# A change to a kernel

A Trainium2 kernel in raw Bass. Each change is traced through the code before it is run; then its result is given, and at the end why.

## The inputs

From the reference program:

~~~python
D_MODEL = 1024
BATCH = 1
SEQ = 256
DEPTH = 1
DEC_BATCH = 8
DEC_SEQ = 1
PAST_LEN = 1024
PAGE_SIZE = 128
SSM_EXPAND = 2
D_INNER = SSM_EXPAND * D_MODEL
SSM_HEAD_DIM = 64
SSM_HEADS = D_INNER // SSM_HEAD_DIM
SSM_GROUPS = 4
SSM_HEADS_PER_GROUP = SSM_HEADS // SSM_GROUPS
D_STATE = 128
CONV_WIDTH = 4
CONV_DIM = D_INNER + 2 * SSM_GROUPS * D_STATE
SSD_CHUNK = 128
ATTN_HEAD_DIM = 64
HEADS_PER_DIL_GROUP = 4
DIL_GROUPS = ((128, 1), (512, 4), (2048, 16))
N_ATTN_HEADS = HEADS_PER_DIL_GROUP * len(DIL_GROUPS)
ATTN_WIDTH = N_ATTN_HEADS * ATTN_HEAD_DIM
ATTN_OUT_WIDTH = HEADS_PER_DIL_GROUP * ATTN_HEAD_DIM
PROJ_SIZES = (D_INNER, CONV_DIM, SSM_HEADS, ATTN_WIDTH, ATTN_WIDTH, ATTN_WIDTH, D_MODEL, D_MODEL)
D_IN_PROJ = D_INNER + CONV_DIM + SSM_HEADS + 3 * ATTN_WIDTH + 2 * D_MODEL
N_EXPERTS = 32
TOP_K = 4
D_FF = D_MODEL
SWIGLU_LIMIT = 7.0
SWIGLU_ALPHA = 1.702
MOE_BLOCK = 128
ALPHA = (2.0 * DEPTH) ** 0.25
BETA = (8.0 * DEPTH) ** -0.25
~~~

The reference program's inputs, by name, type and shape:

~~~text
x_prompt: float32 [1, 256, 1024]
x_sample: float32 [8, 1, 1024]
state_ssm: float32 [1, 8, 32, 64, 128]
state_conv: float32 [1, 8, 3, 3072]
cache_kv_w128: float32 [1, 8, 128, 2, 4, 64]
cache_kv_w512: float32 [1, 8, 512, 2, 4, 64]
cache_kv_w2048: float32 [1, 8, 2048, 2, 4, 64]
w_in: float32 [1, 1024, 9504]
conv_w: float32 [1, 4, 3072]
conv_b: float32 [1, 3072]
dt_bias: float32 [1, 32]
a_log: float32 [1, 32]
d_skip: float32 [1, 32]
ssm_norm_g: float32 [1, 2048]
w_out_ssm: float32 [1, 2048, 1024]
w_out_attn: float32 [1, 256, 1024]
w_out: float32 [1, 1024, 1024]
ln1_g: float32 [1, 1024]
ln1_b: float32 [1, 1024]
w_router: float32 [1, 1024, 32]
b_router: float32 [1, 32]
w_gate_up: float32 [1, 32, 1024, 2048]
b_gate_up: float32 [1, 32, 2048]
w_down: float32 [1, 32, 1024, 1024]
b_down: float32 [1, 32, 1024]
ln2_g: float32 [1, 1024]
ln2_b: float32 [1, 1024]
~~~

## The kernel

This version passes the check below. Parts that the changes do not touch are left out, as marked.

~~~python
from contextlib import ExitStack
import numpy as np
import concourse.bass as bass
from concourse import mybir
F32 = mybir.dt.float32
F32R = mybir.dt.float32r
I32 = mybir.dt.int32
U32 = mybir.dt.uint32
ALU = mybir.AluOpType
ACT = mybir.ActivationFunctionType
X = mybir.AxisListType.X
P = 128
D = 1024
KT = D // P
TP, TS = 256, 8
T = TP + TS
# ... lines 17 to 20 left out
ZT, XT, QT, GT = 16, 24, 18, 16
# ... lines 22 to 24 left out
NT = 74
DT_COL = INNER + CONV_DIM
NH, DH, HG = 12, 64, 4
# ... lines 28 to 36 left out
BLK = 64
MAX_OV = 16
MAX_BLK = NE + MAX_OV
CH = 2048
RING = 5
HL = 4
N_PROJ = 37
N_SSM, N_ATT, N_OUT = 8, 1, 4
# ... lines 45 to 51 left out
NQ, QW = 4, 32
def bc(ap, shape):
    return ap.broadcast_to(shape)
def build(nc, x_prompt, x_sample, state_ssm, state_conv, cache_kv_w128, cache_kv_w512, cache_kv_w2048, w_in,
# ... lines 56 to 64 left out
    def S(name):
        if name not in sems:
            sems[name] = keep.enter_context(nc.semaphore(name))
        return sems[name]
    class Chain:
        def __init__(self, eng, name):
            self.eng, self.sem, self.n = eng, S(name), 0
        def then(self, ins):
            self.n = self.n + 1
            ins.then_inc(self.sem, 1)
            self.eng.wait_ge(self.sem, self.n)
    with keep:
# ... lines 77 to 79 left out
        bank = [psum[:, i, :] for i in range(8)]
# ... lines 81 to 92 left out
        def reached(name):
            s, names = next((s, names) for s, names in STAGES.items() if name in names)
            return S(s), names.index(name) + 1
# ... lines 96 to 104 left out
        with ExitStack() as raw:
            wlow = sb(raw, "wlow", [P, RING, CH], F32R)
        wnat = sb(keep, "wnat", [P, RING, CH])
# ... lines 108 to 115 left out
        def place(words, name, shape, dt=F32):
            with ExitStack() as spot:
                if words:
                    sb(spot, name + "_gap", [P, words])
                return sb(spot, name, shape, dt)
        SM, XB = 0, 912
        QK = XB + XT * T
        ZA = QK + QT * T
        SA = ZA + ZT * T
        XX = SA + 7680
# ... lines 126 to 138 left out
        gates = place(SA, "gates", [P, GT, T])
# ... lines 140 to 143 left out
        x_tok = place(ZA, "x_tok", [P, 3, D])
# ... lines 145 to 149 left out
        rows = place(SA, "rows", [29, CONV_DIM])
        dts = place(SA + 3072, "dts", [HEADS, 8, T])
        bgu_rows = place(SA + 5184, "bgu_rows", [P, 4, P])
        gn_rows = place(SA + 7232, "gn_rows", [ZT, P])
        ctmp = place(HA + 4096, "ctmp", [P, 3, 2, T])
        acb = place(SA, "acb", [P, 3, HPG, P])
        xdt = place(SA + 3072, "xdt", [P, 2, 512])
        xw = place(SA + 4096, "xw", [P, 2, 512])
        btok = place(SA + 5120, "btok", [P, 2, P])
        cbm = place(SA + 5376, "cbm", [P, 2, P])
        ctile = place(SA + 5632, "ctile", [P, HPG, P])
        s0 = place(SA + 6656, "s0", [P, 512])
        hT = place(SA + 7168, "hT", [P, 512])
# ... lines 163 to 174 left out
        rel = place(XB + 4992, "rel", [P, 3 * P])
        ast = place(XB + 5376, "ast", [P, 8, 2, NH])
        pT = place(XB + 5568, "pT", [P, 2, 3 * P])
        reli = bias[:, 0, :].bitcast(I32)
        relb = bias[:, 1, :].bitcast(I32)
        pa = place(HA + 4096, "pa", [P, NH, 3 * P])
        keys01 = place(HA, "keys01", [P, 2, TS, 256])
        vsel2 = place(HA, "vsel2", [P, TS, 256])
        qk = place(QK, "qk", [P, 2, 3, 256])
        pj = place(QK + 1536, "pj", [P, TS, 3, QW])
        sown = place(QK + 2304, "sown", [P, 2, 256])
        own_head = place(QK + 2816, "own_head", [P, NQ])
        own_token = place(QK + 2824, "own_token", [P, NQ])
        qkvs = place(SA + 4224, "qkvs", [TS, QT, P])
        qsplit = place(SA + 4224, "qsplit", [P, 768], F32R)
        oT = place(SA + 6528, "oT", [P, 2, T])
        sst = place(SA + 7056, "sst", [TS, 8, NH])
        stok = place(SA + 7152, "stok", [P, NH, TS])
        sback = place(SA + 7344, "sback", [TS, P])
# ... lines 194 to 199 stand in the diff
        wmx = place(XX, "wmx", [P, 2, CH])
        wmh = place(XX + 2 * CH, "wmh", [P, 4, CH])
        lns = place(XX + 6 * CH, "lns", [QW + TS, 2, 512])
        bdn = place(XX + 6 * CH, "bdn", [P, D])[BLK:BLK + NE, :]
        moe = ExitStack()
        xres = sb(moe, "xres", [P, 3, D])
        lnp = sb(moe, "lnp", [P, 2, D])
        fifth_a = sb(moe, "fifth_a", [P, CH])
        sb(moe, "moe_gap", [P, QK - 6144 - D])
        x1 = sb(moe, "x1", [P, 3, D])
        lg = sb(moe, "lg", [P, 3, NE])
        wr = sb(moe, "wr", [P, KT, NE])
        br = sb(moe, "br", [P, NE])
        lncol = sb(moe, "lncol", [P, KT])
        bw = sb(moe, "bw", [P, NE])
        mx = sb(moe, "mx", [P, 3, 8])
        ix = sb(moe, "ix", [P, 3, 8], U32)
        ixf = sb(moe, "ixf", [P, 3, 8])
        gate = sb(moe, "gate", [P, 3, TOPK])
# ... lines 219 to 231 left out
        with ExitStack() as behind:
            gtok = sb(behind, "gtok", [P, TP])
# ... lines 234 to 259 left out
        part_cols = (slice(0, P), slice(P + TS, T), slice(P, P + TS))
        moe.close()
        hturn = place(0, "hturn", [P, 2 * 2 * KT * QW])
        hb = place(D, "hb", [P, 2 * 2 * KT * QW])
        orow_last = place(D, "orow_last", [P, 512])
        gtok_last = place(D + 512, "gtok_last", [P, TP])
        gsam_last = place(D + 512 + TP, "gsam_last", [P, BLK])
        sg = place(2 * D, "sg", [P, 2, KT * QW])
        hst = place(2 * D + 512, "hst", [P, KT, 2, QW])
# ... lines 269 to 274 left out
        def raw_ready(eng, n):
            eng.wait_ge(S(f"raw_landed{n % RING}"), 16 * (n // RING + 1))
        def native_slot(i):
            return (i + 2) % RING
        def native_ready(eng, i):
            eng.wait_ge(S(f"native_landed{native_slot(i)}"), 16 * (i // RING + 1))
        def half_of(ring, m):
            return ring[:, (m // 2) % RING, :].rearrange("p (k n) -> p k n", k=KT)[:, :, (m % 2) * P:(m % 2) * P + P]
        def high_of(m):
            return wh[:, m % HL, :].rearrange("p (k n) -> p k n", k=KT)
        def w_in_col(u):
            if u < 4:
                return 2 * INNER + 256 * u
            if u < 12:
                return INNER + 256 * (u - 4)
            if u < 20:
                return 256 * (u - 12)
            return DT_COL + HEADS + 256 * (u - 20)
        def conv_tile(f):
            return 16 + f if f < X0 else f - X0
        a_scratch = nc.dram_tensor("a_scratch", (HEADS, TP), F32, kind="Internal").ap()
        x_scratch = nc.dram_tensor("x_scratch", (ZT, P, TS), F32, kind="Internal").ap()
        y_scratch = nc.dram_tensor("y_scratch", (ZT, P, TS), F32, kind="Internal").ap()
        def by_pool(m):
# ... lines 299 to 304 stand in the diff
        def in_halves(m):
            return m % PLACES in SPLIT_PLACES
        def moe_half(m, a_):
            if m % PLACES == SPLIT_PLACES[0]:
                return (fifth_a, fifth_b)[a_][:, :]
            if m % PLACES == SPLIT_PLACES[1]:
                return (wnat[:, 4, :], spare[:, 2, :])[a_]
            return moe_slot(m)[:, a_, :]
        def moe_sem(m):
            return S(f"moe_in{m % PLACES}")
        def moe_landed(eng, m, rep=0):
            parts = 2 if in_halves(m) else 1
            eng.wait_ge(moe_sem(m), 16 * parts * (m // PLACES + 1) + 16 * parts * rep)
        def first_chunk(b):
            return PAIR * b - 2
        def gate_up_done(eng, b):
            eng.wait_ge(S("chunk_used"), GU_CH if isinstance(b, int) and b == 0 else PAIR * b + 2)
        block = keep.enter_context(nc.Block())
        @block.sync
        def _(sp):
# ... lines 325 to 359 left out
            for u in range(N_PROJ):
# ... lines 361 to 394 left out
                elif u == 17:
                    with nc.allow_non_contiguous_dma(reason="eight tokens"):
                        sp.wait_ge(S("conv_done"), 12)
                        sp.dma_start(by_feature(x_scratch), xbc[:, X0:X0 + ZT, TP:T]).then_inc(S("xs_out"), 16)
# ... lines 399 to 411 left out
            def native(i):
# ... lines 413 to 416 left out
                dst = wnat[:, native_slot(i), :]
                if i < N_SSM:
                    pair, half = divmod(i, 2)
                    dst = dst.rearrange("p (k c) -> p k c", k=KT)
                    src = w_out_ssm[0, half * D:half * D + D, pair * 256:pair * 256 + 256].rearrange("(k p) c -> p k c", p=P)
                elif i == N_SSM:
                    dst = dst.rearrange("p (a c) -> p a c", a=2)
                    src = w_out_attn[0].rearrange("(a p) c -> p a c", p=P)
                else:
                    r = 256 * (i - N_SSM - N_ATT)
                    dst = dst.rearrange("p (a c) -> p a c", a=2)
                    src = w_out[0, r:r + 256, :].rearrange("(a p) c -> p a c", p=P)
                sp.dma_start(dst, src).then_inc(S(f"native_landed{native_slot(i)}"), 16)
# ... lines 430 to 435 left out
            for gi, (w, _) in enumerate(DIL):
                for kv in range(2):
# ... lines 438 to 441 left out
                    else:
                        sp.dma_start(prompt_kv[gi][0, 0, w - TP:w, kv].rearrange("(t p) h e -> p t (h e)", p=P),
# ... lines 444 to 446 left out
            for i in range(RING, N_SSM + N_ATT + N_OUT):
                native(i)
                move_cache(next(pieces))
                if i < N_SSM:
                    move_cache(next(pieces))
            def gate_up(m, e, j):
                rows_ = wgu[bass.ds(e, 1), j * 256:(j + 1) * 256, :]
                if in_halves(m):
                    for a_ in range(2):
                        sp.dma_start(moe_half(m, a_), rows_.rearrange("e (p a) n -> p (e a) n", a=2)[:, a_, :]).then_inc(
                            moe_sem(m), 16)
                else:
                    sp.dma_start(moe_slot(m).rearrange("p a n -> p (a n)"), rows_.rearrange(
                        "e (p a) n -> p (e a n)", a=2)).then_inc(moe_sem(m), 16)
            def down(m, e, j):
                rows_ = wdn[bass.ds(e, 1), j * 512:(j + 1) * 512, :]
                if in_halves(m):
                    for a_ in range(2):
                        sp.dma_start(moe_half(m, a_).rearrange("p (a n) -> p a n", a=2), rows_.rearrange(
                            "e (p a) n -> p (e a) n", a=4)[:, 2 * a_:2 * a_ + 2, :]).then_inc(moe_sem(m), 16)
                else:
                    sp.dma_start(moe_slot(m).rearrange("p a n -> p (a n)"), rows_.rearrange(
# ... lines 469 to 471 left out
            for m in range(10):
                if m == 4:
                    for piece in pieces:
                        move_cache(piece)
                    sp.wait_ge(S("native_used"), N_SSM)
                elif m == 5:
                    sp.wait_ge(S("branch_b"), KT // 2)
                    sp.wait_ge(S("native_used"), N_SSM + 1)
                elif m == 6:
                    sp.wait_ge(S("native_used"), N_SSM + 3)
                elif m == 7:
                    sp.wait_ge(S("mix_psum"), 3)
# ... lines 484 to 516 left out
            for a_ in range(2):
                sp.dma_start(moe_half(m, a_).rearrange("p (a n) -> p a n", a=2), wdn[bass.ds(last, 1), 0:512, :].rearrange(
                    "e (p a) n -> p (e a) n", a=4)[:, 2 * a_:2 * a_ + 2, :]).then_inc(moe_sem(m + a_), 16)
            sp.wait_ge(S("chunk_used"), m + 2 - PLACES)
            quarter = moe_slot(m + 1).rearrange("p a (c n) -> p (a c) n", c=2)
            for i, c in enumerate((slice(0, 2), slice(2, 3), slice(3, 4))):
                sp.dma_start(quarter[:, c, :], wdn[bass.ds(last, 1), 512:1024, :].rearrange(
                    "e (p a) n -> p (e a) n", a=4)[:, c, :]).then_inc(S(f"moe_last{i}"), 16)
            for t in range(2):
                for half in range(2):
                    cols = slice(512 * half, 512 * half + 512)
                    sp.wait_ge(S("y_ready"), 2 * t + half + 1)
                    sp.dma_start(y_prompt[0, t * P:(t + 1) * P, cols], x1[:, t, cols]).then_inc(S("y_out"), 16)
            sp.wait_ge(S("y_out"), 64)
        @block.gpsimd
        def _(pool):
# ... lines 533 to 555 left out
            def low(m):
                if by_pool(m):
                    pool.wait_ge(S("high_done"), m + 1)
                    g.tensor_tensor(half_of(wlow, m), half_of(wraw, m), high_of(m).bitcast(F32),
                                    ALU.subtract).then_inc(S("low_pool"), 1)
# ... lines 561 to 595 left out
            for gi, (w, _) in enumerate(DIL):
                if w > TP:
                    dst = prompt_kv[gi][0, 0, 0:w - TP].rearrange("(p a) t h e -> p a (t h e)", p=P)
                    g.dma_start(dst, bc(zero[:, :].unsqueeze(1), [P, (w - TP) // P, 512])).then_inc(
                        S("zeros_out"), 16)
            pool.wait_ge(S("native_used"), N_SSM)
            g.memset(blkbase[:, :], 0.0).then_inc(S("pool_z"), 1)
            g.tensor_tensor(strict[:, :], later[:, :], ident[:, :], ALU.subtract).then_inc(S("ecol_ready"), 1)
# ... lines 604 to 616 left out
            def row_in_block(n, e):
                g.tensor_tensor(sl[:, :], slot[:, :, bass.ds(e, 1)].rearrange("p t e -> p (t e)"),
                                bc(blkbase[:, 0:1], [P, 3]), ALU.subtract).then_inc(S("sl_ready"), 1)
# ... lines 620 to 645 left out
        def _(act):
            a = nc.scalar
            own = Chain(act, "act_chain")
            for k in range(KT):
                act.wait_ge(S("xT_psum"), k + 1)
                a.activation(xh[:, k, :], bank[(k + 4) % 8][:, 0:T], ACT.Copy).then_inc(S("xh_done"), 1)
            def high(m):
# ... lines 653 to 655 left out
                a.activation(high_of(m), half_of(wraw, m), ACT.Copy).then_inc(S("high_done"), 1)
            raw_ready(act, 0)
            a.activation(high_of(0)[:, 0:4, :], half_of(wraw, 0)[:, 0:4, :], ACT.Copy).then_inc(S("high_done"), 1)
            for m in range(1, HL):
                high(m)
                if m == 1:
                    act.wait_ge(S("wdt_in"), 16)
                    a.activation(wdt_h[:, :, :], wdt[:, :, :], ACT.Copy).then_inc(stage("wdt_high"), 1)
            act.wait_ge(*reached("params_psum"))
            for i in range(2):
                a.activation(cs[:, 12 * i:12 * i + 12, 0:29], bank[i][:, 0:12 * 32].rearrange(
                    "p (f c) -> p f c", c=32)[:, :, 0:29], ACT.Copy).then_inc(S("params_ready"), 1)
            a.activation(gn[:, :], bank[3][:, 0:ZT], ACT.Copy).then_inc(S("params_ready"), 1)
            def slot(m):
                act.wait_ge(S("tile_done"), m + 1)
                out = bank[6 + m % 2][:, 0:T]
                if m < XT:
# ... lines 673 to 677 left out
                    a.activation(xbc[:, m, :], out, ACT.Copy)
# ... lines 679 to 682 left out
                elif m < G_AT:
                    a.activation(qkv[:, m - Q_AT, :], out, ACT.Copy).then_inc(S("bank_free"), 1)
                else:
                    a.activation(gates[:, m - G_AT, :], out, ACT.Sigmoid).then_inc(S("bank_free"), 1)
                if m + HL < NT:
# ... lines 688 to 691 left out
            for u in range(XT // 2):
# ... lines 693 to 700 left out
                if u == 1:
                    act.wait_ge(*reached("acum_ready"))
                    a.activation(dts[:, 4, 0:TP], dts[:, 4, 0:TP], ACT.Exp, scale=-1.0).then_inc(S("dt_exp"), 1)
                    a.activation(hcol[:, 4:5], acum[:, 1, P - 1:P], ACT.Exp).then_inc(S("dt_exp"), 1)
                    a.activation(dts[:, 7, 8:16], dts[:, 3, TP:T], ACT.Exp).then_inc(S("dt_exp"), 1)
                    act.dma_start(a_scratch, acum[:, :, :].rearrange("h c l -> h (c l)")).then_inc(S("a_out"), 16)
                if u == 3:
                    act.wait_ge(*reached("dt_psum"))
                    a.activation(dtok[:, :, :], bank[0][:, 0:6 * HEADS].rearrange("p (a h) -> p a h", a=6),
                                 ACT.Copy).then_inc(S("dtok_ready"), 1)
                    a.activation(feat[:, :], bank[1][:, 0:32], ACT.Copy).then_inc(S("dtok_ready"), 1)
                    a.activation(dec1[:, :], bank[2][:, 0:HEADS], ACT.Copy).then_inc(S("dtok_ready"), 1)
# ... lines 713 to 718 left out
            def ssd_prepare(it):
# ... lines 720 to 723 left out
                a.activation(btok[:, it % 2, :], bank[1][:, 0:P], ACT.Copy).then_inc(S("btok_ready"), 1)
# ... lines 725 to 736 left out
            def first_state(gi):
# ... lines 738 to 741 left out
                a.activation(s0[:, :], bank[5], ACT.Copy).then_inc(S("s0_ready"), 1)
            def state_out(gi):
                act.wait_ge(S("hturn_psum"), gi + 1)
                a.activation(hT[:, :], bank[5], ACT.Copy).then_inc(S("hout_ready"), 1)
# ... lines 746 to 750 left out
            a.activation(bcrow[:, :], bank[3][:, 0:2 * P], ACT.Copy).then_inc(S("bcrow_ready"), 1)
# ... lines 752 to 811 left out
            for t in range(2):
                act.wait_ge(S("kv_psum"), t + 1)
                a.activation(kvtok[:, t, :, :], psum[:, 3 * t:3 * t + 3, :].rearrange("p b (f c) -> p (b f) c", c=P),
                             ACT.Copy).then_inc(S("kvtok_ready"), 1)
# ... lines 816 to 822 left out
            a.activation(qkvs[:, 0:16, :], psum[0:TS, 0:4, :].rearrange("p b (f c) -> p (b f) c", c=P),
                         ACT.Copy).then_inc(S("qkvs_ready"), 1)
            a.activation(qkvs[:, 16:18, :], bank[0][QW:QW + TS, 0:2 * P].rearrange("p (f c) -> p f c", c=P),
                         ACT.Copy).then_inc(S("qkvs_ready"), 1)
            act.wait_ge(S("rel_ready"), 5)
            a.activation(qsplit[BLK:BLK + TS, :], psum[0:TS, 0:2, :].rearrange("p b c -> p (b c)")[:, 0:768],
                         ACT.Copy).then_inc(stage("qhi_done"), 1)
# ... lines 830 to 842 left out
            def scaled(n):
                hg, gi = divmod(n, 3)
                h = gi * HG + hg
                a.activation(pa[:, h, 0:P], pa[:, h, 0:P], ACT.Copy, scale=ast[:, 7, 0, h:h + 1]).then_inc(
# ... lines 847 to 849 left out
            for n in range(NH):
# ... lines 851 to 858 left out
                a.activation(pT[:, n % 2, :], bank[n % 2][:, 0:3 * P], ACT.Copy).then_inc(S("pT_ready"), 1)
            act.wait_ge(*reached("sarg_ready"))
            a.activation(ss[:, :, :], ss[:, :, :], ACT.Exp).then_inc(stage("sexp_done"), 1)
            act.wait_ge(*reached("ssum_ready"))
            a.activation(sst[:, 3, :], sst[:, 2, :], ACT.Ln).then_inc(stage("sln_done"), 1)
            act.wait_ge(*reached("sdiff_ready"))
            a.activation(sst[:, 5, :], sst[:, 5, :], ACT.Exp).then_inc(stage("sw_done"), 1)
            act.wait_ge(*reached("pj_psum"))
            act.wait_ge(*reached("pj_clear"))
            for gi, (_, d) in enumerate(DIL):
                n = min(P, PAST // d)
                a.activation(pj[0:n, :, gi, 0:HG].rearrange("p b h -> p h b"),
                             bank[0][0:n, 32 * gi:32 * gi + 32].rearrange("p (h b) -> p h b", b=TS),
                             ACT.Copy).then_inc(S("pj_ready"), 1)
            act.wait_ge(S("oT_ready"), 3)
            act.wait_ge(S("kv_out"), 16 * 12)
            act.dma_start(xres[:, 0:2, :], x_prompt[0].rearrange("(t p) d -> p t d", p=P)).then_inc(S("xres_in"), 16)
            act.dma_start(xres[0:TS, 2, :], x_sample.rearrange("b s d -> (b s) d")).then_inc(S("xres_in"), 16)
            act.dma_start(lnp[:, 0, :], ln1_g.broadcast_to([P, D])).then_inc(S("xres_in"), 16)
            act.dma_start(lnp[:, 1, :], ln1_b.broadcast_to([P, D])).then_inc(S("xres_in"), 16)
            act.dma_start(bdn[:, :], b_down[0]).then_inc(S("router_in"), 16)
            def deviation(t, nth, r=None):
# ... lines 881 to 886 stand in the diff
            a.activation(x1T[2][:, :, :], bank[5][:, 0:KT * TS].rearrange("p (k i) -> p k i", k=KT), ACT.Copy).then_inc(
                S("x1T_ready"), 1)
            act.wait_ge(S("x1T_psum"), 2)
            a.activation(x1T[0][:, :, :], psum[:, 6:8, :].rearrange("p b (k i) -> p (b k) i", i=P), ACT.Copy).then_inc(
                S("x1T_ready"), 1)
            act.wait_ge(*reached("lpart0_psum"))
            a.activation(lpart[:, 0:P + TS], bank[4][:, 0:P + TS], ACT.Copy).then_inc(S("lpart_ready"), 1)
            deviation(1, 2)
            for half in range(2):
                act.wait_ge(S("x1T_psum"), 3 + half)
                a.activation(x1T[1][:, 4 * half:4 * half + 4, :], bank[half].rearrange("p (k i) -> p k i", i=P),
                             ACT.Copy).then_inc(S("x1T_ready"), 1)
            act.wait_ge(*reached("lpart1_psum"))
            a.activation(lpart[:, P + TS:T], bank[2][:, 0:P], ACT.Copy).then_inc(S("lpart_ready"), 1)
            act.wait_ge(*reached("gdiff_ready"))
            a.activation(gate[:, :, :], gate[:, :, :], ACT.Exp).then_inc(stage("gexp_done"), 1)
            act.wait_ge(S("x1_done"), 6)
            act.dma_start(lnp[:, 0, :], ln2_g.broadcast_to([P, D])).then_inc(S("ln2_in"), 16)
            act.dma_start(lnp[:, 1, :], ln2_b.broadcast_to([P, D])).then_inc(S("ln2_in"), 16)
# ... lines 906 to 910 left out
            a.activation(gmT[:, :], bank[3][BLK:BLK + NE, 0:T], ACT.Copy).then_inc(stage("gmT_ready"), 1)
            act.wait_ge(*reached("rank_psum"))
            a.activation(strict[:, :], ident[:, :], ACT.Copy, scale=ALPHA).then_inc(stage("eye_ready"), 1)
# ... lines 914 to 920 left out
            def expert_rows(b):
                act.wait_ge(S("chunk_used"), PAIR * b + 10)
                a.activation(orow[:, :], bank[2], ACT.Copy).then_inc(S("orow_ready"), 1)
            def gate_rows(b, at=2, tok=gtok, sam=gsam):
                act.wait_ge(S("gt_done"), b + 1)
                a.activation(tok[:, :], bank[at][:, 0:TP], ACT.Copy)
                a.activation(sam[0:BLK, 0:TS], bank[at][0:BLK, TP:T], ACT.Copy)
                a.activation(sam[BLK:P, QW:QW + TS], bank[at][BLK:P, TP:T], ACT.Copy).then_inc(S("gt_ready"), 1)
# ... lines 929 to 940 left out
            a.activation(orow_last[:, :], bank[0], ACT.Copy).then_inc(S("orow_ready"), 1)
            st, both = lnst[:, 1, :], psum[:, 5:7, :].rearrange("p h n -> p (h n)")
            act.wait_ge(S("sums_done"), 2)
            own.then(a.activation(hturn[:, :], both, ACT.Copy, accum_out=st[:, 0:1]))
            own.then(a.activation(st[:, 12:13], st[:, 0:1], ACT.Copy, scale=-1.0 / D))
            deviation(0, 3)
            own.then(a.activation(hturn[:, :], both, ACT.Square, bias=st[:, 12:13], accum_out=st[:, 1:2]))
            own.then(a.activation(st[:, 14:15], st[:, 1:2], ACT.Copy, scale=1.0 / D, bias=EPS))
            a.activation(st[:, 14:15], st[:, 14:15], ACT.Sqrt).then_inc(S("std_done"), 1)
            act.wait_ge(*reached("yst_ready"))
            a.activation(lnst[QW:QW + TS, 2, 6:12], lnst[0:TS, 2, 0:6], ACT.Copy)
            a.activation(lnst[0:TS, 2, 6:12], lnst[QW:QW + TS, 2, 0:6], ACT.Copy).then_inc(stage("yswap_ready"), 1)
# ... lines 953 to 959 left out
        def _(dve):
            v = nc.vector
            own = Chain(dve, "dve_chain")
            for k in range(KT):
                dve.wait_ge(S("xh_done"), k + 1)
                v.tensor_tensor(xl[:, k, :], bank[(k + 4) % 8][:, 0:T], xh[:, k, :].bitcast(F32), ALU.subtract).then_inc(
                    S("xl_done"), 1)
            def low(m):
                if by_pool(m):
                    return
                dve.wait_ge(S("high_done"), m + 1)
                v.tensor_tensor(half_of(wlow, m), half_of(wraw, m), high_of(m).bitcast(F32), ALU.subtract).then_inc(
                    S("low_done"), 1)
            raw_ready(dve, 0)
            own.then(v.tensor_copy(high_of(0)[:, 4:8, :], half_of(wraw, 0)[:, 4:8, :]))
            dve.wait_ge(S("high_done"), 1)
            for ks in (slice(0, 4), slice(4, 8)):
                v.tensor_tensor(half_of(wlow, 0)[:, ks, :], half_of(wraw, 0)[:, ks, :],
                                high_of(0)[:, ks, :].bitcast(F32), ALU.subtract).then_inc(
                                    *((stage("low_half"), 1) if ks.start == 0 else (S("low_done"), 1)))
            low(1)
            dve.wait_ge(*reached("wdt_high"))
            v.tensor_tensor(wdt_l[:, :, :], wdt[:, :, :], wdt_h[:, :, :].bitcast(F32), ALU.subtract).then_inc(
# ... lines 983 to 1004 left out
            for c in range(2):
                last = v.tensor_scalar(dts[:, 4, c * P:(c + 1) * P], acum[:, c, :], acum[:, c, P - 1:P], None,
                                       ALU.subtract)
            last.then_inc(stage("acum_ready"), 1)
            v.tensor_copy(dts[:, 7, 0:8], dts[:, 2, TP:T]).then_inc(S("dt_ready"), 1)
# ... lines 1010 to 1014 left out
            v.tensor_tensor(dts[:, 5, 0:TP], dts[:, 4, 0:TP], dts[:, 2, 0:TP], ALU.mult).then_inc(S("dt_ready"), 1)
# ... lines 1016 to 1018 left out
            def convolve(u):
# ... lines 1020 to 1022 left out
                for m in range(1, CW):
                    for k in range(2):
                        t = ctmp[:, u % 3, k, :]
                        last = v.scalar_tensor_tensor(out=t[:, m:TP], in0=xbc[:, 2 * u + k, 0:TP - m],
                                                      scalar=cs[:, f + k, 3 - m:4 - m], in1=t[:, m:TP], op0=ALU.mult,
# ... lines 1028 to 1030 left out
                t = ctmp[:, u % 3, :, TP:T]
# ... lines 1032 to 1045 left out
            xs_ = xbc[:, X0:X0 + ZT, TP:T]
# ... lines 1047 to 1049 left out
            def ssd_prepare(it):
                gi, c = divmod(it, 2)
                heads = slice(gi * HPG, (gi + 1) * HPG)
# ... lines 1053 to 1068 left out
            def ssd_finish(it):
                gi, c = divmod(it, 2)
                cols = slice(c * P, (c + 1) * P)
# ... lines 1072 to 1075 left out
                for f in range(4):
                    x = xbc[:, X0 + 4 * gi + f, cols]
# ... lines 1078 to 1134 left out
            for i in range(ZT // 2):
                if i == 4:
# ... lines 1137 to 1139 left out
                    v.tensor_tensor(zz[:, :, TP:T], zz[:, :, TP:T], xs_, ALU.mult).then_inc(S("yz_ready"), 1)
                if i in (2, 5):
                    low(64 + i // 5)
                z = zz[:, 2 * i:2 * i + 2, 0:TP]
                last = v.tensor_tensor(z, z, xbc[:, X0 + 2 * i:X0 + 2 * i + 2, 0:TP], ALU.mult)
# ... lines 1145 to 1180 left out
            def gated_a(pair):
                dve.wait_ge(S("native_used"), 2 * pair + 2)
                if pair == 0:
                    dve.wait_ge(S("bank_free"), NT)
                ga = gates[:, 2 * pair:2 * pair + 2, :]
                v.tensor_tensor(ga, psum[:, 6:8, 0:T], ga, ALU.mult).then_inc(S("a_read"), 1)
            for h in range(NH):
                if h == 6:
                    dve.wait_ge(*reached("qhi_done"))
                    v.tensor_tensor(qsplit[BLK + QW:BLK + QW + TS, :],
                                    psum[0:TS, 0:2, :].rearrange("p b c -> p (b c)")[:, 0:768],
                                    qsplit[BLK:BLK + TS, :].bitcast(F32), ALU.subtract).then_inc(stage("qlo_ready"), 1)
# ... lines 1193 to 1205 left out
            def merge_weights(st, n, dims, ready):
# ... lines 1207 to 1213 left out
                for gi in range(3):
                    last = v.tensor_tensor(st(5, gi), lse[gi], st(4, 0), ALU.subtract)
# ... lines 1216 to 1274 left out
            v.tensor_tensor(ss[:, :, :], ss[:, :, :], bc(sst[:, 0, :].unsqueeze(2), [TS, NH, P + 1]),
                            ALU.subtract).then_inc(stage("sarg_ready"), 1)
# ... lines 1277 to 1295 left out
            v.tensor_tensor(sown[:, :, :].rearrange("p r (h e) -> p r h e", e=DH),
                            bank[5].rearrange("p (r h e) -> p r h e", r=2, e=DH),
                            bc(own_head[:, :].unsqueeze(1).unsqueeze(3), [P, 2, HG, DH]), ALU.mult).then_inc(
                S("sown_ready"), 1)
            dve.wait_ge(*reached("so_psum"))
            v.tensor_copy(oT[:, :, TP:T], bank[4][:, 0:2 * TS].rearrange("p (f b) -> p f b", b=TS)).then_inc(
                S("oT_ready"), 1)
            gated_a(3)
            for pair in range(KT // 2):
                dve.wait_ge(S("branch_b"), pair + 1)
                if pair == 0:
                    dve.wait_ge(S("router_w"), 48)
                    v.tensor_tensor(bw[:, :], bank[0][:, 288:288 + NE], br[:, :], ALU.add).then_inc(S("bw_ready"), 1)
                gb = gates[:, KT + 2 * pair:KT + 2 * pair + 2, :]
                own.then(v.tensor_tensor(gb, psum[:, 2 * pair:2 * pair + 2, 0:T], gb, ALU.mult))
                dve.wait_ge(S("a_read"), pair + 1)
                ga = gates[:, 2 * pair:2 * pair + 2, :]
                v.tensor_tensor(ga, ga, gb, ALU.add).then_inc(S("merge_done"), 1)
            def statistics(t, nth):
                r = P if t < 2 else TS
# ... lines 1316 to 1321 stand in the diff
            own.then(v.memset(ixf[:], -1.0))
            v.memset(mx[:], 0.0)
            v.memset(cnt[:, 3, :], 1.0)
            own.then(v.memset(gsum[:], 1.0))
            own.then(v.tensor_reduce(fold[:, :], ident[:, :].rearrange("p (q e) -> p e q", e=NE), X, ALU.add))
            dve.wait_ge(S("xres_in"), 64)
            dve.wait_ge(S("ecol_ready"), 7)
            dve.wait_ge(S("bw_ready"), 1)
            def centred(nth, t):
                r = P if t < 2 else TS
                st = lnst[0:r, t, :]
                dve.wait_ge(S("mix_psum"), nth + 1)
                if t == 2:
                    for q in range(NQ):
                        cols = slice(256 * q, 256 * q + 256)
                        last = v.scalar_tensor_tensor(out=x1[0:r, t, cols], in0=xres[0:r, t, cols], scalar=ALPHA,
                                                      in1=bank[4][QW * q:QW * q + TS, 0:256], op0=ALU.mult, op1=ALU.add)
                    own.then(last)
                for half in range(2):
                    cols = slice(512 * half, 512 * half + 512)
                    if t < 2:
                        own.then(v.scalar_tensor_tensor(out=x1[0:r, t, cols], in0=xres[0:r, t, cols], scalar=ALPHA,
                                                        in1=bank[2 * t + half], op0=ALU.mult, op1=ALU.add))
                    last = v.bn_stats(st[:, 6 * half:6 * half + 6], x1[0:r, t, cols])
                own.then(last)
                statistics(t, nth)
                for half in range(2):
                    cols = slice(512 * half, 512 * half + 512)
                    xs_ = x1[0:r, t, cols]
                    v.scalar_tensor_tensor(out=xs_, in0=xs_, scalar=st[:, 12:13], in1=lnp[0:r, 0, cols],
                                           op0=ALU.subtract, op1=ALU.mult).then_inc(S("x1_rows"), 1)
# ... lines 1353 to 1357 left out
            def normed(t, turned):
                r = P if t < 2 else TS
                for half in range(2):
                    dve.wait_ge(S("x1T_psum"), turned + half if t == 1 else turned)
                    cols = slice(512 * half, 512 * half + 512)
                    xs_ = x1[0:r, t, cols]
                    v.scalar_tensor_tensor(out=xs_, in0=xs_, scalar=lnst[0:r, t, 14:15], in1=lnp[0:r, 1, cols],
# ... lines 1365 to 1367 left out
                r = P if t < 2 else TS
                own.then(v.scalar_tensor_tensor(out=lg[0:r, t, :], in0=logits[t], scalar=lnst[0:r, t, 14:15],
                                                in1=bw[0:r, :], op0=ALU.mult, op1=ALU.add))
                own.then(v.max(mx[0:r, t, :], lg[0:r, t, :]))
                own.then(v.max_index(ix[0:r, t, :], mx[0:r, t, :], lg[0:r, t, :]))
                own.then(v.tensor_copy(ixf[0:r, t, :], ix[0:r, t, :]))
            def chosen(lo, hi):
                n = hi - lo
                own.then(v.tensor_tensor(pick[:, lo:hi, :, :], bc(ecol[:, :].unsqueeze(1).unsqueeze(1), [P, n, TOPK, NE]),
                                         bc(ixf[:, lo:hi, 0:TOPK].unsqueeze(3), [P, n, TOPK, NE]), ALU.is_equal))
                v.tensor_reduce(mask[:, lo:hi, :], pick[:, lo:hi, :, :].rearrange("p t j e -> p t e j"), X,
                                ALU.add).then_inc(S("mask_made"), 1)
            def less_top(t):
                r = P if t < 2 else TS
                return v.tensor_scalar(gate[0:r, t, :], mx[0:r, t, 0:TOPK], mx[0:r, t, 0:1], None, ALU.subtract)
            rank, total = bank[6][:, 0:3 * NE].rearrange("p (t e) -> p t e", e=NE), bank[7][:, 0:NE]
            def row_numbers(lo, hi):
                own.then(v.scalar_tensor_tensor(out=sl0[:, lo:hi, :], in0=rank[:, lo:hi, 0:2], scalar=1.0,
                                                in1=mask[:, lo:hi, 0:2], op0=ALU.add, op1=ALU.mult))
# ... lines 1387 to 1392 stand in the diff
            one_over(1, 0)
            normed(2, 1)
            normed(0, 2)
            dve.wait_ge(*reached("logits0_psum"))
            top(0)
            chosen(0, 1)
            centred(2, 1)
            one_over(2, 1)
            top(2)
            dve.wait_ge(S("consts_ready"), 2)
            dve.wait_ge(*reached("rank0_psum"))
            dve.wait_ge(S("mask_made"), 1)
            row_numbers(0, 1)
            first_one_hot(0, oneh, 0, 1).then_inc(stage("oneh_first"), 1)
            normed(1, 3)
            dve.wait_ge(*reached("logits1_psum"))
            top(1)
            chosen(1, 3)
            less_top(0)
# ... lines 1412 to 1426 left out
            own.then(v.tensor_tensor(delta, incl, over_, ALU.subtract))
# ... lines 1428 to 1519 left out
            def less_mean(t, op):
                for half in range(2):
                    cols = slice(512 * half, 512 * half + 512)
                    last = v.scalar_tensor_tensor(out=x1[:, t, cols], in0=bank[3 + 2 * t + half], scalar=lnst[:, t, 12:13],
                                                  in1=lnp[:, 0, cols], op0=op, op1=ALU.mult)
                return last
            def last_rows(t):
                for half in range(2):
                    cols = slice(512 * half, 512 * half + 512)
                    v.scalar_tensor_tensor(out=x1[:, t, cols], in0=x1[:, t, cols], scalar=lnst[:, t, 14:15],
                                           in1=lnp[:, 1, cols], op0=ALU.mult, op1=ALU.add).then_inc(S("y_ready"), 1)
# ... lines 1531 to 1535 left out
            own.then(less_mean(0, ALU.subtract))
# ... lines 1537 to 1548 left out
            own.then(v.scalar_tensor_tensor(out=ysamp[:, :], in0=bank[7][0:both, :], scalar=st[:, 12:13], in1=lns[:, 0, :],
                                            op0=ALU.subtract, op1=ALU.mult))
# ... lines 1551 to 1554 left out
        def _(pe):
# ... lines 1556 to 1571 left out
            def project(m):
# ... lines 1573 to 1575 left out
                if m:
                    pe.wait_ge(S("low_pool" if by_pool(m) else "low_done"), lows_before(m))
                else:
                    pe.wait_ge(*reached("low_half"))
                hi, lo = high_of(m), half_of(wlow, m)
                for k in range(KT):
                    if m == 0 and k == 4:
                        pe.wait_ge(S("low_done"), 1)
                    mm(out, hi[:, k, :], xh[:, k, :], start=(k == 0), stop=False)
                    mm(out, hi[:, k, :], xl[:, k, :], start=False, stop=False)
                    last = mm(out, lo[:, k, :], xh[:, k, :], start=False, stop=(k == KT - 1))
# ... lines 1587 to 1608 left out
            for a_, k in enumerate((2, 3, 5)):
                for c in range(2):
                    src = acum[:, c, :] if k == 3 else dts[:, k, c * P:(c + 1) * P]
                    o = (2 * a_ + c) * HEADS
# ... lines 1613 to 1620 left out
            def ssd_prepare(it):
                gi, c = divmod(it, 2)
                cols = slice(c * P, (c + 1) * P)
# ... lines 1624 to 1630 left out
                for f in range(4):
                    tr(bank[0][:, f * P:(f + 1) * P], xbc[:, X0 + 4 * gi + f, cols], ident[:, :])
                tr(bank[1][:, 0:P], xbc[:, B0 + gi, cols], ident[:, :])
                mm(bank[1][:, P:2 * P], xbc[:, B0 + gi, cols], xbc[:, C0 + gi, cols], start=True, stop=True).then_inc(
# ... lines 1635 to 1665 left out
            def bc_spread(b):
# ... lines 1667 to 1670 left out
                for gi in range(GROUPS):
                    rows_ = slice(QW * gi, QW * gi + QW)
                    one = QW * gi + QW - TS + b
                    last = mm(bank[2 + b % 2][rows_, 0:2 * P], bc(ident[rows_, one:one + 1], [QW, QW]), bcrow[rows_, :],
# ... lines 1675 to 1725 left out
            for gi in range(GROUPS):
                rows_ = slice(QW * gi, QW * gi + QW)
                last = mm(bank[gi][:, 0:T], bc(ident[rows_, QW * gi:QW * gi + 1], [QW, P]), rstd[rows_, :], start=True,
# ... lines 1729 to 1731 left out
            def sample_turns():
                pe.wait_ge(*reached("norm_done"))
                for f in range(QT):
                    if f < 16:
                        last = tr(bank[f // 4][0:TS, (f % 4) * P:(f % 4 + 1) * P], qkv[:, f, TP:T], ident[:, :])
                    else:
                        last = mm(bank[0][QW:QW + TS, (f - 16) * P:(f - 15) * P], qkv[:, f, TP:T], ident[:, :],
                                  start=True, stop=True)
                last.then_inc(stage("qkvs_psum"), 1)
            def scores(h):
                if h >= 2:
                    pe.wait_ge(S("score_read"), h - 1)
                rows_ = slice(DH * (h % 2), DH * (h % 2) + DH)
                q, k = qkv[rows_, Q0 + h // 2, :], qkv[rows_, K0 + h // 2, :]
# ... lines 1746 to 1748 left out
            def from_ssm(n):
                pair, r = divmod(n, 4)
                c = 2 * pair + r // 2
                if n == 0:
                    pe.wait_ge(*reached("norm_done"))
                    pe.wait_ge(S("bank_free"), NT)
                if r == 0 and pair:
                    pe.wait_ge(S("a_read"), pair)
                if r % 2 == 0:
                    native_ready(pe, c)
                w = wnat[:, native_slot(c), :].rearrange("p (k n) -> p k n", k=KT)
# ... lines 1760 to 1777 left out
            def weights_times_v(m):
                hg, gi = divmod(m, 3)
                pe.wait_ge(S("pT_ready"), m + 1)
                rows_ = slice(DH * (hg % 2), DH * (hg % 2) + DH)
                cols = slice((hg // 2) * P, (hg // 2) * P + P)
                vcol = slice((hg % 2) * DH, (hg % 2) * DH + DH)
                vt = kvtok[:, :, 6 + 2 * gi + hg // 2, vcol]
                mm(bank[2][rows_, cols], vt[:, 0, :], pT[:, m % 2, 0:P], start=(gi == 0), stop=(gi == 2))
                mm(bank[3][rows_, cols], vt[:, 0, :], pT[:, m % 2, P:2 * P], start=(gi == 0), stop=False)
                mm(bank[3][rows_, cols], vt[:, 1, :], pT[:, m % 2, 2 * P:3 * P], start=False,
                   stop=(gi == 2)).then_inc(S("pv_done"), 1)
            def query_spread(b):
# ... lines 1790 to 1794 left out
                rows_ = slice(BLK, BLK + QW + TS)
                one = bc(own_rows2[rows_, b:b + 1], [QW + TS, P])
                q = qsplit[rows_, :]
# ... lines 1798 to 1856 left out
                for r in range(2):
                    last = mm(bank[4][:, TS * f + NQ * r:TS * f + NQ * r + NQ], sown[:, r, f * P:(f + 1) * P],
                              own_token[:, :], start=False, stop=(r == 1))
            last.then_inc(stage("so_psum"), 1)
            def native_rows(i):
                native_ready(pe, i)
                return wnat[:, native_slot(i), :].rearrange("p (a n) -> p a n", a=2)
            from_ssm(15)
            pe.wait_ge(S("router_w"), 48)
            for k in range(KT):
                mm(bank[0][:, 288:288 + NE], bc(lncol[:, k:k + 1], [P, P]), wr[:, k, :], start=(k == 0), stop=(k == KT - 1))
            pe.wait_ge(S("oT_ready"), 3)
            w = native_rows(N_SSM)
            for m in range(KT):
                if m == 6:
                    pe.wait_ge(S("a_read"), 4)
                for a_ in range(2):
                    last = mm(bank[m][:, 0:T], w[:, a_, m * P:(m + 1) * P], oT[:, a_, :], start=(a_ == 0),
                              stop=(a_ == 1))
# ... lines 1876 to 1885 stand in the diff
            for a_ in range(2):
                mix_rows(0, 0, a_)
            pe.wait_ge(S("merge_done"), KT // 2)
            for k in range(KT):
                for q in range(NQ):
                    last = mm(bank[4][QW * q:QW * q + TS, 0:256], gates[:, k, TP:T], w[k // 2][:, k % 2, 256 * q:256 * q + 256],
                              start=(k == 0), stop=(k == KT - 1))
            last.then_inc(S("mix_psum"), 1)
            def turn_rows(t, ks):
                r = P if t < 2 else TS
                for k in ks:
                    at = (bank[6 + k // 4][:, (k % 4) * P:(k % 4 + 1) * P], bank[k // 4][:, (k % 4) * P:(k % 4 + 1) * P],
                          bank[5][:, TS * k:TS * k + TS])[t]
                    last = tr(at, x1[0:r, t, k * P:(k + 1) * P], ident[0:r, 0:r])
                last.then_inc(S("x1T_psum"), 1)
            def logits_part(t, i):
                at = bank[2] if t == 1 else bank[4]
                cols = slice(0, P) if t == 1 else part_cols[t]
                for q in range(NQ):
                    last = mm(at[QW * q:QW * q + QW, cols], wr[:, 4 * i + q, :], x1T[t][:, 4 * i + q, :], start=(i == 0),
# ... lines 1906 to 1926 left out
            for t in range(2):
                for j in range(N_OUT):
                    for a_ in range(2):
                        if t == 1 and j == 3 and a_ == 1:
# ... lines 1931 to 1933 left out
                        if t or j:
                            last = mix_rows(t, j, a_)
                    if j == N_OUT - 1:
                        last.then_inc(S("mix_psum"), 1)
# ... lines 1938 to 1975 left out
            def experts_bias():
# ... lines 1977 to 1981 left out
                for half in range(2):
                    mm(bank[7][QW * half:QW * half + TS, :], gmT[:, TP:T], bdn[:, 512 * half:512 * half + 512],
# ... lines 1984 to 1992 left out
            def gather(n, rows_=oneh, at=0):
                pe.wait_ge(S("oneh_ready"), n + 1)
                for h in range(2):
                    for t in range(3):
                        for q in range(NQ):
                            last = mm(bank[at][q * QW:(q + 1) * QW, 256 * h:256 * h + 256], rows_[:, t, h * QW:(h + 1) * QW],
                                      of_quarter(t, q), start=(t == 0), stop=(t == 2))
                last.then_inc(S("gath_done"), 1)
            def gate_up(b, m0, rep, js=range(GU_CH), x_rows=xst, at=0):
                pe.wait_ge(S("xst_ready"), b + 1)
                for j in js:
                    moe_landed(pe, m0 + j, rep)
                    for a_ in range(2):
                        w = moe_half(m0 + j, a_).rearrange("p (u j q c) -> p q u j c", u=2, j=2, q=NQ)
                        k = 2 * j + a_
# ... lines 2008 to 2012 left out
            def down(b, m0, rep, js=range(DN_CH), at=2, final=False):
                pe.wait_ge(S("hst_ready"), b + 1)
                rows_ = hst_last if final else hst
                if at == 2:
                    pe.wait_ge(S("gt_ready"), b + 1)
                for j in js:
# ... lines 2019 to 2021 left out
                    for c in range(4):
# ... lines 2023 to 2028 left out
                        for half in range(2):
                            col = (c % 2) * D + 512 * half
                            last = mm(bank[at][BLK * half:BLK * half + BLK, :], rows_[:, k, :, :].rearrange("p h r -> p (h r)"),
# ... lines 2032 to 2040 left out
            def combine(b, final, first=False):
# ... lines 2042 to 2045 left out
                for t in range(2):
                    for half in range(2):
                        rows_ = slice(BLK * half, BLK * half + BLK)
                        last = mm(bank[3 + 2 * t + half], tok[rows_, t * P:(t + 1) * P], out[rows_, :], start=first,
# ... lines 2050 to 2091 left out
            def blocks(lo, hi):
                with pe.Fori(lo, hi) as n:
# ... lines 2094 to 2112 left out
_OUTS = ([(1, TP, D), (TS, 1, D), (1, 1, HEADS, HP, NST), (1, 1, CW - 1, CONV_DIM)]
# ... lines 2114 to 2130 left out
~~~

## The check

Each version is built for the chip and then run in the instruction-level simulator with its race detector on. The run must end, and the outputs must be finite and agree with the reference within bounds. A version can fail by a data race, a semaphore race, a deadlock, NaN or inf, wrong values, a read of memory that it has not written, or a refusal by the build. The simulator fills memory that was never written with NaN and refuses most reads of bytes that still belong to an earlier tile.

## Change 1, to the kernel above

~~~diff
--- before.py
+++ after.py
@@ -194,6 +194,9 @@
         vsel1 = place(XX, "vsel1", [P, TS, 256])
         ss = place(XX + 2048, "ss", [TS, NH, P + 1])
         selfo = place(SM, "selfo", [TS, NH * DH])
+        mix_hi = place(SA + 2112, "mix_hi", [P, 4, D], F32R)
+        gates_hi = place(SA + 6272, "gates_hi", [P, KT // 2, TP], F32R)
+        gates_lo = place(SA + (KT // 2) * T, "gates_lo", [P, KT // 2, T], F32R)
         keys_of = (keys01[:, 0], keys01[:, 1], keys2[:, :, :])
         vsel = (vsel0[:, :, :], vsel1[:, :, :], vsel2[:, :, :])
         own_rows = ident[:, :].rearrange("p (q r) -> p q r", r=QW)
@@ -299,6 +302,16 @@
             return 30 <= m < 58
         def lows_before(m):
             return sum(by_pool(i) == by_pool(m) for i in range(m + 1))
+        MIX_ACT = ("w4", "w5", "g4", "w6", "g6", "w7")
+        MIX_DVE = ("g4", "g6", "w4", "w5", "w6", "w7")
+        def mix_high_ready(eng, what):
+            eng.wait_ge(S("high_done"), NT + MIX_ACT.index(what) + 1)
+        def mix_low_ready(eng, what):
+            eng.wait_ge(S("low_done"), lows_before(NT - 1) + MIX_DVE.index(what) + 1)
+        def mix_part(ring, k):
+            return ring[:, native_slot(N_SSM + N_ATT + k // 2), (k % 2) * D:(k % 2 + 1) * D]
+        def mix_high(k):
+            return mix_hi[:, (3, 2, 0, 1)[k - 4], :]
         def moe_slot(m):
             return (whm[:, 0:2, :], wmh[:, 0:2, :], wmh[:, 2:4, :], wmx[:, :, :], None, wnat[:, 0:2, :], wnat[:, 2:4, :],
                     spare[:, 0:2, :], None)[m % PLACES]
@@ -881,6 +894,21 @@
                 r = r or (P if t < 2 else TS)
                 act.wait_ge(S("var_ready"), nth + 2)
                 a.activation(lnst[0:r, t, 14:15], lnst[0:r, t, 14:15], ACT.Sqrt).then_inc(S("std_done"), 1)
+            def mix_split(k):
+                native_ready(act, N_SSM + N_ATT + k // 2)
+                if k > 5:
+                    act.wait_ge(S("merge_done"), 2 * (k - 5))
+                a.activation(mix_high(k), mix_part(wnat, k), ACT.Copy).then_inc(S("high_done"), 1)
+            def gates_split(k):
+                act.wait_ge(S("merge_done"), k // 2 + 1)
+                act.wait_ge(S("branch_b"), KT // 2)
+                a.activation(gates_hi[:, k - 4:k - 2, :], gates[:, k:k + 2, 0:TP], ACT.Copy).then_inc(S("high_done"), 1)
+            mix_split(4)
+            mix_split(5)
+            gates_split(4)
+            mix_split(6)
+            gates_split(6)
+            mix_split(7)
             deviation(2, 0)
             deviation(0, 1)
             act.wait_ge(S("x1T_psum"), 1)
@@ -1316,6 +1344,16 @@
                 st = lnst[0:r, t, :]
                 own.then(v.bn_aggr(st[:, 12:14], st[:, 0:12]))
                 v.tensor_scalar(st[:, 14:15], st[:, 13:14], EPS, None, ALU.add).then_inc(S("var_ready"), 1)
+            def mix_low(k):
+                mix_high_ready(dve, f"w{k}")
+                v.tensor_tensor(mix_part(wlow, k), mix_part(wnat, k), mix_high(k).bitcast(F32),
+                                ALU.subtract).then_inc(S("low_done"), 1)
+            def gates_low(k):
+                mix_high_ready(dve, f"g{k}")
+                v.tensor_tensor(gates_lo[:, k - 4:k - 2, 0:TP], gates[:, k:k + 2, 0:TP],
+                                gates_hi[:, k - 4:k - 2, :].bitcast(F32), ALU.subtract).then_inc(S("low_done"), 1)
+            gates_low(4)
+            gates_low(6)
             for z in (x1[:, 2, :], lg[:], gate[:], pick[:], mask[:]):
                 last = v.memset(z, 0.0)
             own.then(last)
@@ -1387,6 +1425,9 @@
             def first_one_hot(n, at, lo, hi):
                 return v.tensor_tensor(at[:, lo:hi, :], bc(iota64[:, :].unsqueeze(1), [P, hi - lo, BLK]),
                                        bc(sl0[:, lo:hi, n:n + 1], [P, hi - lo, BLK]), ALU.is_equal)
+            dve.wait_ge(S("mix_psum"), 1)
+            for k in range(4, KT):
+                mix_low(k)
             centred(0, 2)
             centred(1, 0)
             one_over(0, 2)
@@ -1876,10 +1917,19 @@
                 if m % 2:
                     last.then_inc(S("branch_b"), 1)
             def mix_rows(t, j, a_):
+                k = 2 * j + a_
+                rows_ = slice(t * P, t * P + P)
+                if t == 0 and k >= 4:
+                    mix_low_ready(pe, f"w{k}")
                 for half in range(2):
-                    last = mm(bank[2 * t + half], gates[:, 2 * j + a_, t * P:t * P + P],
-                              w[j][:, a_, 512 * half:512 * half + 512], start=(j == 0 and a_ == 0),
-                              stop=(j == N_OUT - 1 and a_ == 1))
+                    out, cols = bank[2 * t + half], slice(512 * half, 512 * half + 512)
+                    if k < 4:
+                        last = mm(out, gates[:, k, rows_], w[j][:, a_, cols], start=(k == 0), stop=False)
+                        continue
+                    hi, lo = mix_high(k)[:, cols], mix_part(wlow, k)[:, cols]
+                    mm(out, gates_hi[:, k - 4, rows_], hi, start=False, stop=False)
+                    mm(out, gates_lo[:, k - 4, rows_], hi, start=False, stop=False)
+                    last = mm(out, gates_hi[:, k - 4, rows_], lo, start=False, stop=(k == KT - 1))
                 return last
             w = [native_rows(N_SSM + N_ATT + j) for j in range(N_OUT)]
             pe.wait_ge(S("merge_done"), 1)
~~~

### Trace

1. Hunks, in order.
 - Placement: `mix_hi` [P,4,1024] at SA+2112, `gates_hi` [P,4,256] at SA+6272, `gates_lo` [P,4,264] at SA+1056, all F32R.
 - Helpers: orders `MIX_ACT` and `MIX_DVE`, waits on `high_done` and `low_done`, views `mix_part` and `mix_high` (index 3,2,0,1 for k=4..7).
 - ACT: six copies w4, w5, g4, w6, g6, w7 before `deviation(2, 0)`, each incrementing `high_done`.
 - DVE: `gates_low(4)`, `gates_low(6)` before the memsets.
 - DVE: a wait for `mix_psum` 1, then `mix_low(4..7)` before `centred(0, 2)`.
 - PE: `mix_rows` uses three F32R products for k≥4 into banks 0 to 3.

2. Do the semaphore counts fit? `high_done` reaches NT=74 from the projections, so w4 gives 75, w5 76, g4 77, w6 78, g6 79, w7 80, in the order of the ACT calls. For `low_done`, `by_pool` takes m=30..57, 28 values, so `lows_before(73)` is 74-28=46. Then g4 is 47, g6 48, w4 49 up to w7 52, in the order of the DVE calls. ACT alone raises the first and DVE alone the second in the printed lines. Counts agree.

3. Can the new waits form a cycle? PE runs k=0,1, then the sample product after `merge_done` 4, then increments `mix_psum` to 1. DVE waits for that 1 before `mix_low(4)`. PE's `mix_low_ready(pe, "w4")` comes in the t=0, j=2 trip, after that increment. ACT's six copies need only the native loads, `merge_done` up to 4 and `branch_b` 4, and DVE produces the merges before `gates_low`. No cycle appears.

4. `wlow` belongs to `raw`, which closes before `wnat` is allocated, and both are [P, RING, CH] of 4 bytes. They appear to occupy the same bytes, so `mix_low` subtracts in place. For k=4, native index 11, slot (11+2)%5=3; for k=6, index 12, slot 4. Does anyone still need the native words? The sample product reads `w[k // 2]` for every k. `dve.wait_ge(S("mix_psum"), 1)` is raised by its last matmul, and the Trainium skill's TensorE page states that matmuls complete in program order. ACT's earlier read is covered by `mix_high_ready`. PE no longer reads native k≥4 for prompt rows. Closed by that wait.

5. `native_ready(act, 11)` waits for `native_landed3` at 16*(11//5+1)=48. Slot 3 takes loads 1, 6, 11, three of 16. For 12, slot 4 takes 2, 7, 12, also 48. Correct.

6. `gates_lo` at SA+1056 is 4*264 words in, so its row k-4 is exactly `gates[:, k]`, and it is written only in columns 0:256. The sample columns 256:264 survive for PE. ACT reads the pair first, and DVE waits for g4 or g6. ACT had waited for `merge_done` 3 or 4, so the merge write is finished before both. In place and ordered.

7. `gates_hi` covers SA+6272 to SA+7296, over the tail of `qkvs`, `oT` (SA+6528 to 7056), `sst` and `stok`. The readers of `oT` are the branch-b matmuls. `act.wait_ge(S("branch_b"), KT // 2)` requires the increment after m=7, the last of them. Closed for `oT`. The other compute readers are the sample attention work that precedes `oT_ready` 3 in the printed order; part of that code is left out.

8. `mix_hi` needs the most care. In words from SA: index 0 (k=6) is 2112..3136, index 1 (k=7) 3136..4160, index 2 (k=5) 4160..5184, index 3 (k=4) 5184..6208. `gates` is [P,16,264] at SA, 0..4224; tile f starts at 264f. Tiles 8..15 are the second branch's gates, which DVE reads and rewrites as `gb` for pair 0..3.
 - k=6: 2112..3136 lies in tiles 8 to 11 (ending at 3168), pairs 0 and 1. Its wait is `merge_done` 2*(6-5)=2, exactly enough.
 - k=7: 3136..4160 reaches tile 15, pair 3. Its wait is `merge_done` 4, enough.
 - k=4: 5184..6208 lies beyond 4224, clear of the gates.
 - k=5: 4160..5184. Tile 15 runs from 3960 to 4224, so words 4160..4224, columns 200..263 of tile 15, lie under the copy. The guard is `if k > 5:`, so k=5 takes no `merge_done` wait.

9. Does something else order w5 after pair 3? DVE's accesses are `own.then(v.tensor_tensor(gb, psum[:, 2 * pair:2 * pair + 2, 0:T], gb, ALU.mult))` with pair=3, over tiles 14 and 15, then the read in `v.tensor_tensor(ga, ga, gb, ALU.add).then_inc(S("merge_done"), 1)`. They follow `branch_b` 4. ACT before `mix_split(5)` has waited for `oT_ready` 3, `kv_out` 192 and `native_landed3` 48. `oT_ready` 3 is raised on DVE before `gated_a(3)` and the pair loop. `kv_out` counts cache output, whose printed DMAs stand before the native loop. Native load 11 is a refill of slot 3, consumed last by load 6; its own waits are left out, but nothing printed ties it to the merge. The DMA list, `deviation` and the two splits are adjacent on ACT with no wait for `branch_b` or `merge_done`. `gates_split(4)`, which has such waits, is issued after `mix_split(5)`.

10. So ACT's write of 64 words per partition and DVE's read and write of `gb` for pair 3 are unordered. If ACT comes first, features of tile 15 for tokens 200..263 are multiplied by w5 weights. If DVE's multiply comes first, the add can still read weights. If ACT is late, the opposite hazard appears: DVE writes in `gb` against the high part of w5. The engines are independent streams that meet only at semaphores.

11. Remaining places. The accumulation group in banks 0..3 begins with k=0 and `stop` falls on k=7's last product, start flags once each. MoE reuse of `wnat` waits on `native_used` and `mix_psum`, behind PE's last products; lines 1931 to 1933 are left out. New operands are SBUF tensors written as F32R by ACT and DVE; the projection's highs and lows are written as F32R too.

12. Weighing: counts, in-place subtractions and PSUM groups hold. The 64-word overlap of w5's high part with gate tile 15 is ordered by no printed line, and it is met before any output could be compared. The forecast is a reported data race between ACT's `mix_split(5)` and DVE's merge of pair 3; wrong values would be its consequence on schedules where ACT runs early.

Verdict before the run: it fails with a data race (chance of passing: 9 in 100).

### Result

The version read memory that it had not written, or went out of bounds.

~~~text
RuntimeError: Attempt to read data for sbuf tensor gates (id: 43) accessed memory that's potentially conflicting with
  - mix_hi (line 78, 
~~~

## Trying a fix

Steps 8 to 10 found it. The cut message names a read of `gates` (id: 43) that meets `mix_hi`, which fits tile 15's last 64 words under w5. The w5 copy must wait for `merge_done` 4, after DVE's last `gb` read.

~~~diff
--- before.py
+++ after.py
@@ -897,6 +897,6 @@
             def mix_split(k):
                 native_ready(act, N_SSM + N_ATT + k // 2)
-                if k > 5:
-                    act.wait_ge(S("merge_done"), 2 * (k - 5))
+                if k > 4:
+                    act.wait_ge(S("merge_done"), KT // 2)
                 a.activation(mix_high(k), mix_part(wnat, k), ACT.Copy).then_inc(S("high_done"), 1)
             def gates_split(k):
~~~

With `merge_done` at 4, DVE has finished every read of tiles 8 to 15, so no `mix_hi` write can precede one. DVE's merges need nothing from the six ACT copies, and ACT waited for 4 later anyway, so no cycle appears and all counts stay. The remaining risk is a second overlap or ordering fault at left-out placements, which the early stop may have hidden. Passing is likelier than not. Chance of passing: 77 in 100.

The patched version passed the check.

The run confirms that `merge_done` 4 before the w5 copy is enough in the simulator; the patched version was not run on a chip. It cures the fault. "no `mix_hi` write can precede one" is too wide: w4 has no such wait, but lies clear of `gates`. Given up is the overlap of w5, g4 and w6 with pair 3's merge. Issuing w5 after g6, with `MIX_ACT` reordered, is another place.

## Why change 1 failed

The deciding rule, refusing a read of bytes that another tile has taken, is the check's. Before the change no ACT copy wrote over the second branch's gates, and DVE's `own.then` ordered its multiply before its add. A chip is exposed too (not run): the Trainium skill's architecture page says engines run in parallel and synchronize only through semaphores.

The trace in hindsight. Steps 8 and 9 found the real place, with the right words and the missing wait. The slip is in step 12, "The forecast is a reported data race". It assumed that the race detector would speak first. The check also refuses a read of bytes that belong to another tile, and step 10 had even written that "the add can still read weights". Such a read, through the old name, meets the ownership check.

Step 10 is also wrong in "If ACT is late, the opposite hazard appears". Once DVE's add is over, a late copy does no harm to the gates. DVE's write to `gb` damages w5's high part when the copy comes before that write, so with ACT early. The patched version leaves only the late copy, which harms neither.

To carry over. When a new tensor is placed over a live one, compare each slice's range with the old tensor's range, and for each overlapping slice find what orders its write after the last read and write of the old bytes. If that order is missing and the late access is a read through the old name, consider the ownership check as well as the race detector.
